# A change to a kernel

A Trainium2 kernel in raw Bass. Each change is traced through the code before it is run; then its result is given, and at the end why.

## The inputs

From the reference program:

~~~python
D_MODEL = 1024
BATCH = 1
SEQ = 256
DEPTH = 2
N_MIXERS = 2
N_RG_LAYERS = (DEPTH + 1) // 2
N_NSA_LAYERS = DEPTH // 2
RMS_EPS = 1e-6
D_FF = 4 * D_MODEL
D_RNN = D_MODEL
RG_BLOCKS = 4
RG_BLOCK_W = D_RNN // RG_BLOCKS
CONV_W = 4
RG_C = 8.0
N_HEADS = 16
HEAD_DIM = D_MODEL // N_HEADS
N_KV_GROUPS = 4
HEADS_PER_GROUP = N_HEADS // N_KV_GROUPS
CMP_LEN = 32
CMP_STRIDE = 16
CMP_RATIO = CMP_LEN // CMP_STRIDE
SLC_LEN = 64
N_SELECT = 16
WINDOW = 512
Q_BLOCK = 128
Q_COLS = N_HEADS * HEAD_DIM
KV_COLS = N_KV_GROUPS * HEAD_DIM
GATE_COLS = 3 * N_HEADS
NSA_IN_COLS = Q_COLS + 6 * KV_COLS + GATE_COLS
ALIBI_MAX = 8.0
NEG_INF = -1e30
FORCE_BONUS = 1e4
CHUNK = 64
N_A = DEPTH // 2
N_B = DEPTH - N_A
ALPHA = (2.0 * DEPTH) ** 0.25
BETA = (8.0 * DEPTH) ** -0.25
A_HEAD_DIM = 64
A_HEADS = D_MODEL // A_HEAD_DIM
LORA_W = 64
LORA_A = 64
LORA_G = 128
GN_EPS = 64e-5
B_HEAD_DIM = 64
B_HEADS = D_MODEL // (2 * B_HEAD_DIM)
SUBLN_EPS = 1e-5
REL_BUCKETS = 32
REL_MAX_DIST = 128
def setup_inputs(seed=0):
    out = dict(first_inputs(seed))
    for name, value in second_inputs(seed + 1).items():
        if name != "x":
            out[name + "_2"] = value
    return out
def setup_inputs(seed=0):
    import zlib
    import numpy as np
    out = dict(_drawn_inputs(seed))
    spreads = {}
    factors = {'norm_mix': 4.052,
     'norm_final': 2.861,
     'rg_b_a': 8.0,
     'rg_b_x': 8.0,
     'nsa_b_gate': 51.377,
     'nsa_pe_k': 60.474,
     'nsa_pe_v': 39.862,
     'a_w1_2': 5.345,
     'a_w2_2': 5.247,
     'a_a0_2': 6.697,
     'a_lnx_g_2': 16.612,
     'a_lnx_b_2': 44.118,
     'b_lam_2': 3.976,
     'b_subln_g_2': 5.523,
     'norm_ffn': 3.864}
    for name, (base, spread) in spreads.items():
        noise = np.random.default_rng([zlib.crc32(name.encode()), seed]).standard_normal(out[name].shape)
        drawn = base * np.exp(spread * noise) if base else spread * noise
        out[name] = __import__('jax').numpy.asarray(drawn.astype(out[name].dtype))
    for name, factor in factors.items():
        out[name] = (out[name] * factor).astype(out[name].dtype)
    return out
~~~

## The kernel

This version passes the check below. Parts that the changes do not touch are left out, as marked.

~~~python
import math
from contextlib import ExitStack
import concourse.bass as bass
import numpy as np
from concourse import mybir
P = 128
D = 1024
T = 256
NC = D // P
FF = 4 * D
TILE = 4096
RING = 4
# ... lines 13 to 20 left out
DH = 64
CMP_LEN, CMP_STRIDE = 32, 16
NCMP = T // CMP_STRIDE - 1
CH = 64
NT = T // CH
LEVELS = 6
KAPPA = math.exp(-0.5)
# ... lines 28 to 37 stand in the diff
TILE_AT = {name: TILE_ORDER.index(name) for name in dict.fromkeys(TILE_ORDER)}
PARAM_COLS = [("norm_mix0", 8), ("norm_mix1", 8), ("norm_ffn0", 8), ("norm_ffn1", 8), ("norm_final", 8),
              ("conv_w", 32), ("conv_b", 8), ("b_a", 8), ("b_x", 8), ("lam", 8),
              ("w_gate", 8 * 48), ("b_gate", 48), ("pe", 2 * CMP_LEN), ("w2", 2 * DH),
              ("mu", 48), ("w0", 8), ("a0", 8), ("k_k", 8), ("k_a", 8), ("r_k", 8), ("lnx_g", 8), ("lnx_b", 8),
              ("da_lam", 4), ("subln_g", 1), ("rel_bias", 8), ("ln_g", 32), ("ln_b", 32)]
PARAM_AT, NPARAM = {}, 0
for _n, _w in PARAM_COLS:
    PARAM_AT[_n] = (NPARAM, _w)
# ... lines 47 to 51 left out
for _n, _w in CONST_COLS:
    CONST_AT[_n] = (NCONST, _w)
    NCONST += _w
def slope(h):
    return 2.0 ** (-8.0 * (h + 1) / HEADS)
TURN, NTURN = {}, 0
def _turns(name, n):
# ... lines 59 to 67 stand in the diff
        _turns(("score", _u), 2)
    if 1 <= _u <= 16:
# ... lines 70 to 72 left out
for _n, _w in [("nsa_o", 4), ("rms3", 1), ("rms4", 1),
               ("w_k", 4), ("w_h", 1), ("a_h", 1), ("w_z", 4), ("a_z", 4), ("kk", 4), ("g_h", 1), ("g_z", 4),
               ("w_r", 4), ("w_v", 4), ("bonus", 4), ("vt", 4), ("gram_b", 8), ("gram_l", 4), ("bt", 4),
# ... lines 76 to 82 left out
for _n, _w in [("gn_m", 4), ("gn_v", 4), ("rw_o", 4), ("ln0", 2), ("ln1", 2),
               ("da_q", 4), ("da_k", 4), ("da_v", 4), ("bias", 6)]:
# ... lines 85 to 93 left out
for _n, _w in [("subln", 4), ("da_o", 4), ("ln2", 2), ("ln3", 2)]:
    _turns(_n, _w)
def build(nc, weights, params, consts, t5, x_in, out):
# ... lines 97 to 103 left out
    with ctx:
# ... lines 105 to 118 left out
        psum = ctx.enter_context(nc.psum_tensor("psum", [P, 8, 512], f32))
# ... lines 120 to 125 left out
        RG_Y, RG_XC, RG_R, RG_I, RG_A, RG_U, RG_HY = 3, 4, 5, 6, 7, 8, 9
        rg_xp = work[:, 10:12, :].rearrange("p a f -> p (a f)")[:, 0:NC * (T + 3)].rearrange("p (c t) -> p c t", c=NC)
        NSA_Q, NSA_O = 2, 10
        nsa_k = work[:, 3, 0:1024].rearrange("p (b c t) -> p b c t", b=2, c=2)
        nsa_v = work[:, 3, 1024:2048].rearrange("p (k b g d) -> p k b g d", k=2, b=2, g=4)
        c_in = work[:, 5, 0:1024].rearrange("p (v c t) -> p v c t", v=2, c=2)
# ... lines 132 to 134 left out
        c_pT = work[:, 7, 1024:2048].rearrange("p (h c t) -> p h c t", h=2, c=2)
        nsa_s = work[:, 8, :].rearrange("p (u q b k) -> p u q b k", u=2, q=2, b=2)
        nsa_pT = work[:, 9, 0:1536].rearrange("p (u b t) -> p u b t", u=2, b=2)
        c_v = small[:, 0:256].rearrange("p (h c d) -> p h c d", h=2, c=2)
        c_hid = small[:, 256:256 + 4 * NCMP].rearrange("p (v n) -> p v n", v=2)
        c_k = small[:, 320:320 + 2 * NCMP]
# ... lines 141 to 143 left out
        SM_LAM, SM_SP = 564, 568
        RW_K, RW_B, RW_SIG, RW_LC, RW_G, RW_R, RW_V, RW_KK, RW_P, RW_TMP = 2, 3, 4, 5, 6, 7, 8, 9, 12, 13
        RW_T1, RW_LM, RW_X, RW_VT, RW_BT, RW_KT = 2, 3, 4, 5, 7, 9
        RW_YO, RW_TMP2, RW_RSTD = 2, 3, 12
# ... lines 148 to 158 left out
        DA_Q, DA_K, DA_O, DA_SQ, DA_RSTD = 2, 3, 9, 10, 11
# ... lines 160 to 167 left out
        def sig(name):
            if name not in sems:
                sems[name] = ctx.enter_context(nc.semaphore(name))
            return sems[name]
# ... lines 172 to 179 left out
        def col(name, i=0, n=1):
            at, w = PARAM_AT[name]
            return par[:, at + i:at + i + n]
# ... lines 183 to 185 left out
        def buf(i, n=1):
            return work[:, i:i + n, :].rearrange("p a f -> p (a f)")
        def chunks(i):
            return work[:, i, :].rearrange("p (c t) -> p c t", c=NC)
        def view(ap, pattern):
            return bass.AP(ap.tensor, ap.offset, [list(ap.ap[0])] + [list(d) for d in pattern])
        def bank(q, n=512):
            return psum[:, q % 8, 0:n]
        def bank2(q, a=2):
            return psum[:, q % 8, :].rearrange("p (a t) -> p a t", a=a)
        def read_out(eng, q):
            eng.wait_ge(bank_taken[q % 8], q // 8 + 1)
# ... lines 198 to 202 left out
            def done(self, ins, name):
                self.n[name] = self.n.get(name, 0) + 1
                self.last = name
                ins.then_inc(sig(name), 1)
            def taken(self, ins, q):
                self.last = f"bank_taken{q % 8}"
                self.n[self.last] = q // 8 + 1
                ins.then_inc(bank_taken[q % 8], 1)
            def settle(self):
                self.eng.wait_ge(sig(self.last), self.n[self.last])
        block = ctx.enter_context(nc.Block())
        @block.sync
        def _(sp):
            sp.dma_start(x[:, :, :], x_in).then_inc(x_loaded, 16)
            sp.dma_start(par[:, :], params).then_inc(params_in, 16)
            sp.dma_start(con[:, :], consts).then_inc(sig("consts_in"), 16)
            sp.dma_start(t5_onehot, t5).then_inc(sig("t5_in"), 16)
            for n in range(RING):
                sp.dma_start(ring[:, n, :], weights[n, :, :]).then_inc(slot_full[n], 16)
            with sp.Fori(1, NTILES // RING) as turn:
# ... lines 223 to 229 stand in the diff
        def _(pe):
            mm = nc.tensor.matmul
            def open_bank(q):
                if q >= 8:
                    pe.wait_ge(bank_taken[q % 8], q // 8)
# ... lines 235 to 256 stand in the diff
                        last.then_inc(bank_filled, 1)
                last.then_inc(slot_used[n % RING], 1)
                add_nothing(bank(q + 1)[:, T:T + 1]).then_inc(bank_filled, 1)
# ... lines 260 to 262 left out
            def project_tokens(name, q, src):
# ... lines 264 to 279 left out
            def mlp(layer, q):
# ... lines 281 to 285 left out
                with pe.Fori(0, FBLOCKS) as i:
                    for m in range(4):
                        for k in range(NC):
                            if m == 0 and k % 2 == 0:
                                pe.wait_ge(sig("weights_split"), i * 8 + (splits0 + k // 2 + 1))
                                pe.wait_ge(sig("acts_split"), 4 * layer + k // 2 + 1)
# ... lines 292 to 294 left out
                    for m in range(4):
                        pe.wait_ge(sig("weights_split"), i * 8 + (splits0 + 4 + m + 1))
                        pe.wait_ge(sig("up_split"), i * 4 + (32 * layer + m + 1))
                        for o in range(NC):
# ... lines 299 to 304 stand in the diff
            pe.wait_ge(sig("zeroed"), 1)
# ... lines 306 to 315 stand in the diff
                for g in range(2):
                    q = TURN["rg_gates"] + 2 * blk + g
                    open_bank(q)
                    for m in range(2):
                        for k in range(2):
                            at = ((g * 4 + blk) * 2 + k) * 256 + m * P
                            last = mm(bank2(q)[:, m, :], w[:, at:at + P], chunks(RG_XC)[:, 2 * blk + k, :],
                                      start=(k == 0), stop=(k == 1))
                    if (blk, g) != (3, 1):
# ... lines 325 to 341 stand in the diff
            for kv in range(2):
                pe.wait_ge(sig("c_blocks"), kv + 1)
                for l in range(CMP_LEN):
                    for hf in range(2):
                        last = mm(psum[half(hf), q % 8, kv * 32:kv * 32 + 2 * NCMP],
                                  w[half(hf), (kv * CMP_LEN + l) * DH:(kv * CMP_LEN + l + 1) * DH],
                                  c_blocks[half(hf), kv, l, :], start=(l == 0), stop=(l == CMP_LEN - 1))
            last.then_inc(slot_used[TILE_AT["nsa_w1"] % RING], 1)
            add_nothing(bank(q)[:, 32:33]).then_inc(bank_filled, 1)
            q = TURN["gate"]
            open_bank(q)
            for th in range(2):
                for k in range(NC):
# ... lines 355 to 362 stand in the diff
            for hf in range(2):
                last = mm(psum[half(hf), q % 8, 0:2 * NCMP], col("w2", 0, DH)[half(hf), :],
                          c_hid[half(hf), 0, :], start=True, stop=True)
            last.then_inc(bank_filled, 1)
            for hf in range(2):
                q = TURN["c_v"] + hf
                open_bank(q)
                for c in range(2):
                    for i in range(4):
                        last = mm(psum[32 * i:32 * i + NCMP, q % 8, c * DH:c * DH + DH],
# ... lines 373 to 378 stand in the diff
                q = TURN["c_score"] + hf
                open_bank(q)
                for th in range(2):
                    for j in range(8):
                        at = (th * 8 + j) * 16
# ... lines 384 to 390 stand in the diff
                q = TURN["c_pT"] + hf
# ... lines 392 to 446 left out
            read_out(pe, TURN[("pv", 7)])
            project("nsa_o0", TURN["nsa_o"], chunks(NSA_O))
# ... lines 449 to 457 stand in the diff
                              start=(k == 0), stop=(k == NC - 1))
                last.then_inc(bank_filled, 1)
            def lora_down(q0, w, at, rows, hid, hid_turn, last_of_tile=False):
                read_out(pe, hid_turn)
                for m in range(NC):
# ... lines 463 to 465 left out
                    last = mm(bank2(q)[:, m % 2, :], w[rows, at + m * P:at + m * P + P], hid,
# ... lines 467 to 472 left out
            def head_sums(q0, src, ready=None, counts=None):
                for i in range(4):
                    q = q0 + i
                    if ready:
                        pe.wait_ge(sig(ready), counts[i])
                    open_bank(q)
                    mm(bank(q), cst("mean_head"), src[:, i * 512:i * 512 + 512],
                       start=True, stop=True).then_inc(bank_filled, 1)
            def per_unit(q, c0, fn, width):
                open_bank(q)
                for c in range(c0, c0 + 512 // (NT * width)):
                    for tc in range(NT):
                        for hf in range(2):
                            at = ((c - c0) * NT + tc) * width
                            lhsT, rhs = fn(half(hf), c, tc)
# ... lines 488 to 494 stand in the diff
            lora_up(TURN["a_h"], w, 512, 64, slice(64, 128), mixes[0], 3)
            lora_down(TURN["w_z"], w, 2048, slice(0, 64), lora_h[0:64, 0, :], TURN["w_h"])
            lora_down(TURN["a_z"], w, 2048, slice(64, 128), lora_h[64:128, 0, :], TURN["a_h"])
# ... lines 498 to 506 stand in the diff
                return lambda hf, c, tc: (src[hf, c, tc * CH:tc * CH + CH], cst("diag")[hf, :])
            read_out(pe, TURN["w_v"] + 3)
            for i in range(4):
                per_unit(TURN["vt"] + i, 2 * i, swap(chunks(RW_V)), CH)
# ... lines 511 to 547 left out
            for tc in range(NT):
# ... lines 549 to 562 left out
                read_out(pe, q)
                heads(q + 1, [lambda hf, c: (rw_y[hf, c, tc, :], rw_g[hf, c, :])])
                read_out(pe, q + 1)
# ... lines 566 to 570 left out
                                  lambda hf, c: (units(RW_KT)[hf, c, tc, :], units(RW_VT)[hf, c, tc, :])])
# ... lines 572 to 588 stand in the diff
            project_tokens("da_v0", TURN["da_v"], x)
# ... lines 590 to 596 left out
            read_out(pe, TURN["da_v"] + 3)
# ... lines 598 to 624 left out
            for i in range(4):
                q = TURN["subln"] + i
                pe.wait_ge(sig("da_sq"), i + 1)
# ... lines 628 to 640 stand in the diff
            done, settle = own.done, own.settle
            A = nc.scalar.activation
            def filled(q):
# ... lines 644 to 657 stand in the diff
                def split(i, j, quarter):
# ... lines 659 to 661 left out
                    f = slice(1024 * quarter, 1024 * quarter + 1024)
                    A(w_split[:, j % 2, 0, f], ring[:, n % RING, f], ACT.Copy).then_inc(sig("weights_high"), 1)
                split_acts(layer, src)
                with act.Fori(0, FBLOCKS // 2) as i:
                    for b in range(2):
                        for quarter in range(4):
                            split(i, 2 * b, quarter)
                        for m in range(4):
                            if m == 0:
                                act.wait_ge(sig("down_done"), i * 2 + ((FBLOCKS + 1) * layer + b + 1))
# ... lines 672 to 676 left out
                            A(up_split[:, 0, m, :], up_sq[:, m, :], ACT.Copy).then_inc(sig("up_high"), 1)
            q = TURN["tv"]
            filled(q)
            taken(A(tv_rows[0:8, :], psum[0:8, q % 8, 0:384], ACT.Copy), q)
            act.wait_ge(x_loaded, 16)
            square_norm()
            act.wait_ge(sig("sp_abs"), 1)
            done(A(small[:, SM_SP:SM_SP + 8], small[:, SM_SP:SM_SP + 8], ACT.Exp, scale=-1.0), "sp_exp")
            root_norm(1)
            act.wait_ge(sig("conv_padded"), 1)
            for i in range(4):
# ... lines 688 to 697 stand in the diff
                    filled(q)
                    for m in range(2):
                        c = 2 * blk + m
                        ins = A(chunks(dst)[:, c, :], bank2(q)[:, m, :], ACT.Sigmoid, bias=col(bias, c))
# ... lines 702 to 704 left out
            for i in range(2):
                for c in range(4 * i, 4 * i + 4):
                    A(chunks(RG_A)[:, c, :], chunks(RG_R)[:, c, :], ACT.Exp, scale=small[:, SM_SP + 16 + c:SM_SP + 17 + c])
                    ins = A(chunks(RG_U)[:, c, :], chunks(RG_R)[:, c, :], ACT.Tanh,
                            scale=small[:, SM_SP + 8 + c:SM_SP + 9 + c])
                done(ins, "rg_decay")
            for i in range(2):
# ... lines 712 to 749 stand in the diff
                taken(A(nsa_v[:, i, :, :, :].rearrange("p b g d -> p (b g d)"), bank(q), ACT.Copy), q)
            for i in range(2):
                q = TURN["c_pT"] + i
                filled(q)
                taken(A(c_pT[:, i, :, :].rearrange("p c t -> p (c t)"), bank(q), ACT.Copy), q)
            for u in range(17):
# ... lines 756 to 764 left out
                if u >= 1:
# ... lines 766 to 771 left out
                    for br in range(2):
# ... lines 773 to 784 stand in the diff
                filled(q)
                taken(A(chunks(RW_K)[:, 2 * i:2 * i + 2, :], bank2(q), ACT.Copy), q)
# ... lines 787 to 791 left out
            taken(A(lora_h[64:128, 0, :], psum[64:128, q % 8, 0:T], ACT.Copy), q)
# ... lines 793 to 839 left out
            for tc in range(NT):
# ... lines 841 to 846 left out
                taken(A(chunks(RW_YO)[:, :, tc * CH:tc * CH + CH],
                       bank(q + 2).rearrange("p (c i) -> p c i", c=NC), ACT.Copy), q + 2)
            for i in range(4):
                s = slice(i * 512, i * 512 + 512)
                read_out(act, TURN["gn_m"] + i)
                done(A(buf(RW_TMP2)[:, s], buf(RW_YO)[:, s], ACT.Square), "gn_sq")
            for i in range(4):
                s = slice(i * 512, i * 512 + 512)
# ... lines 855 to 862 stand in the diff
            layer_norm(2)
            for i in range(4):
                q = TURN["da_q"] + i
                filled(q)
                taken(A(chunks(DA_Q)[:, 2 * i:2 * i + 2, :], bank2(q), ACT.Copy, scale=DH ** -0.5), q)
            for i in range(4):
                q = TURN["da_k"] + i
                filled(q)
                taken(A(chunks(DA_K)[:, 2 * i:2 * i + 2, :], bank2(q), ACT.Copy), q)
# ... lines 872 to 907 left out
        def _(dve):
# ... lines 909 to 911 left out
            def filled(q):
                dve.wait_ge(bank_filled, q + 1)
            def step(ins):
                done(ins, "vector_step")
            def recip_norm(q, eps):
                filled(q)
                taken(V.tensor_scalar(stat[:, 0, 0:T], bank(q, T), eps, None, ALU.add), q)
                settle()
                done(V.reciprocal(stat[:, 0, 0:T], stat[:, 0, 0:T]), "norm_recip")
            def rms_norm(q, n, g, dst):
                recip_norm(q, RMS_EPS)
                dve.wait_ge(sig("norm_rstd"), n)
# ... lines 924 to 934 stand in the diff
                    step(V.scalar_tensor_tensor(x[:, c, :], x[:, c, :], col("ln_g", (n - 1) * 8 + c),
                                                stat[:, 0, 0:T], ALU.mult, ALU.mult))
                settle()
# ... lines 938 to 944 stand in the diff
                    filled(q)
                    xs = x[:, 2 * i:2 * i + 2, :]
                    if scale is None:
                        taken(V.tensor_tensor(xs, xs, bank2(q), ALU.add), q)
                    else:
                        taken(V.scalar_tensor_tensor(xs, xs, scale, bank2(q), ALU.mult, ALU.add), q)
            def mlp(layer, scale=None):
                n0 = TILE_AT[f"mlp{layer}"]
                src = h if scale is None else x
                def split(i, j, quarter):
                    n = n0 + j
                    dve.wait_ge(sig("weights_high"), i * 16 + (64 * layer + 4 * j + quarter + 1))
                    f = slice(1024 * quarter, 1024 * quarter + 1024)
                    V.tensor_tensor(w_split[:, j % 2, 1, f], ring[:, n % RING, f],
                                    w_split[:, j % 2, 0, f].bitcast(f32),
                                    ALU.subtract).then_inc(sig("weights_split"), 1)
                    if quarter == 3:
                        V.memset(small[:, 639:640], 0.0).then_inc(slot_used[n % RING], 1)
                for k in range(4):
                    dve.wait_ge(sig("acts_high"), 4 * layer + k + 1)
# ... lines 965 to 967 left out
                with dve.Fori(0, FBLOCKS // 2) as i:
                    for b in range(2):
                        for quarter in range(4):
                            split(i, 2 * b, quarter)
                        for m in range(4):
# ... lines 973 to 978 left out
                            V.tensor_tensor(up_split[:, 1, m, :], up_sq[:, m, :], up_split[:, 0, m, :].bitcast(f32),
                                            ALU.subtract).then_inc(sig("up_split"), 1)
                dve.wait_ge(sig("down_done"), (FBLOCKS + 1) * (layer + 1))
                for b in range(4):
                    xs, acc = x[:, 2 * b:2 * b + 2, :], psum[:, b, :].rearrange("p (a t) -> p a t", a=2)
                    if scale is None:
# ... lines 985 to 991 stand in the diff
            dve.wait_ge(x_loaded, 16)
            sp, sp8, nsp8 = (small[:, SM_SP + 8 * i:SM_SP + 8 * i + 8] for i in range(3))
            s1, s2, s3, s4 = (small[:, SM_SP + 24 + 8 * i:SM_SP + 32 + 8 * i] for i in range(4))
            step(V.tensor_scalar(s4, col("lam", 0, 8), -1.0, None, ALU.mult))
            settle()
            done(V.tensor_tensor(sp, col("lam", 0, 8), s4, ALU.max), "sp_abs")
            dve.wait_ge(sig("sp_exp"), 1)
            step(V.tensor_scalar(s1, sp, 2.0, None, ALU.add))
# ... lines 1000 to 1042 left out
            for i in range(2):
                s = slice(i * 1024, i * 1024 + 1024)
# ... lines 1045 to 1047 left out
                for c in range(4 * i, 4 * i + 4):
                    ins = V.tensor_tensor_scan(chunks(RG_HY)[:, c, :], chunks(RG_A)[:, c, :], chunks(RG_U)[:, c, :],
# ... lines 1050 to 1055 stand in the diff
            dve.wait_ge(sig("tv_stored"), 16)
            mlp(0)
            lam = view(col("da_lam"), [[2, 2]])[0:64, :]
            done(V.tensor_tensor(small[0:64, SM_LAM:SM_LAM + 2], lam, view(col("da_lam", 1), [[2, 2]])[0:64, :],
                                 ALU.mult), "lam_prod")
            read_out(dve, TURN["lam"])
            nlam = small[:, SM_NLAM:SM_NLAM + 1]
            step(V.tensor_tensor(nlam, small[:, SM_LAM + 1:SM_LAM + 2], small[:, SM_LAM:SM_LAM + 1], ALU.subtract))
# ... lines 1064 to 1067 left out
            for kv in range(2):
                read_out(dve, TURN["c_in"] + kv)
                for c in range(2):
                    src = view(c_in[:, kv, c, :], [[1, CMP_LEN], [CMP_STRIDE, NCMP]])
# ... lines 1072 to 1156 left out
            rms_norm(TURN["rms4"], 5, "norm_final", x)
            settle()
            step(V.tensor_tensor(h[:, :, 1:T], x[:, :, 0:T - 1], x[:, :, 1:T], ALU.subtract))
            step(V.tensor_scalar(h[:, :, 0:1], x[:, :, 0:1], -1.0, None, ALU.mult))
            settle()
            def mix(i, dst):
# ... lines 1163 to 1169 stand in the diff
            mix(4, 0)
            filled(TURN["w_h"])
            mix(5, 1)
            read_out(dve, TURN["w_k"] + 3)
            for c in range(NC):
                ins = V.tensor_scalar(chunks(RW_KK)[:, c, :], chunks(RW_K)[:, c, :], col("k_k", c), None, ALU.mult)
# ... lines 1176 to 1277 left out
            for i in range(4):
                q = TURN["gn_m"] + i
                filled(q)
                y = buf(RW_YO)[:, 512 * i:512 * i + 512]
                taken(V.tensor_tensor(y, y, bank(q), ALU.subtract), q)
            for i in range(4):
                q = TURN["gn_v"] + i
                filled(q)
                r = buf(RW_RSTD)[:, 512 * i:512 * i + 512]
                taken(V.tensor_scalar(r, bank(q), GN_EPS, None, ALU.add), q)
                settle()
# ... lines 1289 to 1305 stand in the diff
            layer_norm(TURN["ln1"], 2)
            for i in range(6):
# ... lines 1308 to 1365 left out
        def _(pool):
# ... lines 1367 to 1381 left out
            for l in range(1, LEVELS):
                if l > 1:
                    pool.wait_ge(bank_filled, TURN[("inv_t", l - 1)] + 4)
# ... lines 1385 to 1391 stand in the diff
def _tiles(w):
    return [w[:, i * 512:i * 512 + 512].reshape(8, P, 512).transpose(1, 0, 2).reshape(P, TILE)
            for i in range(w.shape[1] // 512)]
def _down(w):
    return [w[i * 512:i * 512 + 512].reshape(4, P, D).transpose(1, 0, 2).reshape(P, TILE)
            for i in range(w.shape[0] // 512)]
def _mlp(up, down):
    return [t for pair in zip(_tiles(up), _down(down)) for t in pair]
# ... lines 1400 to 1407 left out
def _consts():
# ... lines 1409 to 1439 left out
    return np.concatenate([np.asarray(c[name], np.float32).reshape(P, w) for name, w in CONST_COLS], 1), t5
# ... lines 1441 to 1449 stand in the diff
    kv = [w[:, D + b * 256:D + b * 256 + 256] for b in range(6)]
# ... lines 1451 to 1458 stand in the diff
    lora = [i[n][0].reshape(8, P, -1).transpose(1, 0, 2).reshape(P, -1) for n in ("a_w1_2", "a_a1_2", "a_g1_2")]
    lora += [np.concatenate([i["a_w2_2"][0], i["a_a2_2"][0]], 0), i["a_g2_2"][0]]
    t.append(np.concatenate(lora, 1))
    t += _tiles(i["a_w_r_2"][0]) + _tiles(i["a_w_v_2"][0]) + _tiles(i["a_w_o_2"][0])
    t += _mlp(i["mlp_w1_2"][0], i["mlp_w2_2"][0])
    t += _tiles(i["b_w_q_2"][0]) + _tiles(i["b_w_kv_2"]) + _tiles(i["b_w_o_2"][0])
# ... lines 1465 to 1487 left out
    return np.concatenate([np.asarray(v[name]).reshape(P, w) for name, w in PARAM_COLS], 1)
# ... lines 1489 to 1502 left out
~~~

## The check

Each version is built for the chip and then run in the instruction-level simulator with its race detector on. The run must end, and the outputs must be finite and agree with the reference within bounds. A version can fail by a data race, a semaphore race, a deadlock, NaN or inf, wrong values, a read of memory that it has not written, or a refusal by the build. The simulator fills memory that was never written with NaN and refuses most reads of bytes that still belong to an earlier tile.

## Change 1, to the kernel above

~~~diff
--- before.py
+++ after.py
@@ -28,10 +28,10 @@
 MASKED = 1e30
 FBLOCKS = FF // 512
 MLP_TILES = 2 * FBLOCKS
-NORMED_AT = (2, 4, 6, 8)
+NORMED_AT = (4, 12, 20, 28)
 TILE_ORDER = (
-    ["rg_x0", "rg_x1", "rg_y0", "rg_y1", "rg_gates", "rg_o0", "rg_o1"] + ["mlp0"] * MLP_TILES
-    + ["nsa_c", "nsa_w1", "nsa_q0", "nsa_q1", "nsa_k", "nsa_v", "nsa_o0", "nsa_o1"] + ["mlp1"] * MLP_TILES
+    ["rg_x0", "rg_x1", "rg_gates", "rg_y0", "rg_y1", "rg_o0", "rg_o1"] + ["mlp0"] * MLP_TILES
+    + ["nsa_c", "nsa_q0", "nsa_q1", "nsa_w1", "nsa_k", "nsa_v", "nsa_o0", "nsa_o1"] + ["mlp1"] * MLP_TILES
     + ["rw_k0", "rw_k1", "rw_lora", "rw_r0", "rw_r1", "rw_v0", "rw_v1", "rw_o0", "rw_o1"] + ["mlp2"] * MLP_TILES
     + ["da_q0", "da_q1", "da_k0", "da_k1", "da_v0", "da_v1", "da_o0", "da_o1"] + ["mlp3"] * MLP_TILES)
 NTILES = len(TILE_ORDER)
@@ -59,9 +59,9 @@
     global NTURN
     TURN[name] = NTURN
     NTURN += n
-for _n, _w in [("tv", 1), ("rms0", 1), ("rg_x", 4), ("rg_y", 4), ("rg_gates", 8), ("rg_o", 4), ("rms1", 1),
-               ("lam", 1), ("rms2", 1), ("c_in", 2), ("c_hid", 1),
-               ("gate", 1), ("q", 4), ("c_k", 1), ("c_v", 2), ("c_score", 2), ("k", 2), ("v", 2), ("c_pT", 2)]:
+for _n, _w in [("tv", 1), ("rms0", 1), ("rg_x", 4), ("rg_gates", 8), ("rg_y", 4), ("rg_o", 4), ("rms1", 1),
+               ("lam", 1), ("rms2", 1), ("c_in", 2), ("q", 4), ("c_hid", 1),
+               ("gate", 1), ("c_k", 1), ("c_v", 2), ("k", 2), ("c_score", 2), ("v", 2), ("c_pT", 2)]:
     _turns(_n, _w)
 for _u in range(18):
     if _u < 16:
@@ -223,7 +223,7 @@
                 for n in range(RING):
                     sp.wait_ge(slot_used[n], turn * 1)
                     sp.dma_start(ring[:, n, :], weights[turn * RING + n, :, :]).then_inc(slot_full[n], 16)
-            sp.wait_ge(sig("out_ready"), 1)
+            sp.wait_ge(sig("out_ready"), 4)
             sp.dma_start(out, h[:, :, :]).then_inc(sig("out_stored"), 16)
             sp.wait_ge(sig("out_stored"), 16)
         @block.tensor
@@ -235,22 +235,27 @@
             def tile_in(n):
                 pe.wait_ge(slot_full[n % RING], 16 * (n // RING + 1))
                 return ring[:, n % RING, :]
-            def norm_mean(q, src, ready=None, count=0):
-                if ready:
-                    pe.wait_ge(sig(ready), count)
+            def norm_mean(q, src, ready=None, n=0, turns=None, added=0):
                 open_bank(q)
                 for c in range(NC):
+                    if c % 2 == 0:
+                        if ready:
+                            pe.wait_ge(sig(ready), 4 * (n - 1) + c // 2 + 1)
+                        elif turns is not None:
+                            read_out(pe, turns + c // 2)
+                        else:
+                            pe.wait_ge(sig("mlp_added"), 4 * added + c // 2 + 1)
                     last = mm(bank(q, T), cst("mean_d"), src[:, c, :], start=(c == 0), stop=(c == NC - 1))
                 last.then_inc(bank_filled, 1)
-            def project(name, q, src, ready=None, count=0):
-                if ready:
-                    pe.wait_ge(sig(ready), count)
+            def project(name, q, src, ready=None, count=0, part=2):
                 n = TILE_AT[name]
                 w = tile_in(n)
                 for m in range(4):
                     if m % 2 == 0:
                         open_bank(q + m // 2)
                     for k in range(NC):
+                        if ready and m == 0 and k % part == 0:
+                            pe.wait_ge(sig(ready), count + k // part + 1)
                         last = mm(bank2(q + m // 2)[:, m % 2, :], w[:, k * 512 + m * P:k * 512 + m * P + P],
                                   src[:, k, :], start=(k == 0), stop=(k == NC - 1))
                     if m == 1:
@@ -299,6 +304,9 @@
                             last = product(psum[:, o // 2, (o % 2) * T:(o % 2) * T + T], w_split[:, 1, :, :],
                                            m * D + o * P, up_split, m, False, True, skip_group_check=True)
                     last.then_inc(sig("down_done"), 1)
+            def after_mlp(layer, q):
+                if q % 8 < 4:
+                    pe.wait_ge(sig("mlp_added"), 4 * layer + q % 8 + 1)
             pe.wait_ge(params_in, 16)
             pe.wait_ge(sig("consts_in"), 16)
             pe.wait_ge(sig("t5_in"), 16)
@@ -306,10 +314,8 @@
             mm(psum[0:8, TURN["tv"] % 8, 0:384], col("rel_bias", 0, 8)[0:32, :], t5_onehot,
                start=True, stop=True).then_inc(bank_filled, 1)
             norm_mean(TURN["rms0"], chunks(0), "norm_sq", 1)
-            project("rg_x0", TURN["rg_x"], h, "normed", 1)
+            project("rg_x0", TURN["rg_x"], h, "normed", 0)
             project("rg_x1", TURN["rg_x"] + 2, h)
-            project("rg_y0", TURN["rg_y"], h)
-            project("rg_y1", TURN["rg_y"] + 2, h)
             w = tile_in(TILE_AT["rg_gates"])
             for blk in range(4):
                 pe.wait_ge(sig("conv_done"), blk + 1)
@@ -325,17 +331,23 @@
                         last.then_inc(bank_filled, 1)
             last.then_inc(slot_used[TILE_AT["rg_gates"] % RING], 1)
             add_nothing(bank(q)[:, T:T + 1]).then_inc(bank_filled, 1)
-            project("rg_o0", TURN["rg_o"], chunks(RG_HY), "rg_hy", 2)
+            project("rg_y0", TURN["rg_y"], h)
+            project("rg_y1", TURN["rg_y"] + 2, h)
+            project("rg_o0", TURN["rg_o"], chunks(RG_HY), "rg_hy", 0, 4)
             project("rg_o1", TURN["rg_o"] + 2, chunks(RG_HY))
             norm_mean(TURN["rms1"], chunks(0), "norm_sq", 2)
             mlp(0, TURN["rms1"])
             q = TURN["lam"]
             open_bank(q)
+            after_mlp(0, q)
             pe.wait_ge(sig("lam_prod"), 1)
             mm(bank(q, 2), cst("mean_d", slice(0, 64)), small[0:64, SM_LAM:SM_LAM + 2],
                start=True, stop=True).then_inc(bank_filled, 1)
+            after_mlp(0, TURN["rms2"])
             norm_mean(TURN["rms2"], chunks(0), "norm_sq", 3)
-            project("nsa_c", TURN["c_in"], h, "normed", 3)
+            project("nsa_c", TURN["c_in"], h, "normed", 8)
+            project("nsa_q0", TURN["q"], h)
+            project("nsa_q1", TURN["q"] + 2, h)
             w = tile_in(TILE_AT["nsa_w1"])
             q = TURN["c_hid"]
             open_bank(q)
@@ -355,8 +367,6 @@
                     last = mm(bank(q)[:, th * 48:th * 48 + 48], h[:, k, th * P:th * P + P],
                               col("w_gate", k * 48, 48), start=(k == 0), stop=(k == NC - 1))
             last.then_inc(bank_filled, 1)
-            project("nsa_q0", TURN["q"], h)
-            project("nsa_q1", TURN["q"] + 2, h)
             read_out(pe, TURN["c_hid"])
             q = TURN["c_k"]
             open_bank(q)
@@ -373,6 +383,7 @@
                                   c_hid[half(hf), 1, c * NCMP:(c + 1) * NCMP], col("w2", DH, DH)[half(hf), :],
                                   start=True, stop=True)
                 last.then_inc(bank_filled, 1)
+            project("nsa_k", TURN["k"], h)
             read_out(pe, TURN["q"] + 3)
             read_out(pe, TURN["c_v"] + 1)
             for hf in range(2):
@@ -384,7 +395,6 @@
                         last = mm(bank(q)[:, at:at + NCMP], chunks(NSA_Q)[half(hf), j, th * P:th * P + P],
                                   c_k[half(hf), (j // 4) * NCMP:(j // 4 + 1) * NCMP], start=True, stop=True)
                 last.then_inc(bank_filled, 1)
-            project("nsa_k", TURN["k"], h)
             project_tokens("nsa_v", TURN["v"], h)
             pe.wait_ge(sig("c_probs"), 1)
             for hf in range(2):
@@ -449,9 +459,10 @@
             project("nsa_o1", TURN["nsa_o"] + 2, chunks(NSA_O))
             norm_mean(TURN["rms3"], chunks(0), "norm_sq", 4)
             mlp(1, TURN["rms3"])
+            after_mlp(1, TURN["rms4"])
             norm_mean(TURN["rms4"], chunks(0), "norm_sq", 5)
             def lora_up(q, w, at, n, out_rows, src, ready):
-                pe.wait_ge(sig("mixed"), ready)
+                pe.wait_ge(sig("mixed"), 4 * ready)
                 open_bank(q)
                 for k in range(NC):
                     last = mm(psum[out_rows, q % 8, 0:T], w[:, at + k * n:at + k * n + n], src[:, k, :],
@@ -488,7 +499,7 @@
                             last = mm(psum[half(hf), q % 8, at:at + width], lhsT, rhs, start=True, stop=True)
                 last.then_inc(bank_filled, 1)
             mixes = [chunks(0), chunks(1)]
-            project("rw_k0", TURN["w_k"], mixes[0], "mixed", 1)
+            project("rw_k0", TURN["w_k"], mixes[0], "mixed", 0)
             project("rw_k1", TURN["w_k"] + 2, mixes[0])
             w = tile_in(TILE_AT["rw_lora"])
             lora_up(TURN["w_h"], w, 0, 64, slice(0, 64), mixes[1], 2)
@@ -498,9 +509,9 @@
             head_sums(TURN["kk"], buf(RW_TMP), "kk_sq", [1, 1, 2, 2])
             lora_up(TURN["g_h"], w, 1024, 128, slice(0, 128), mixes[1], 4)
             lora_down(TURN["g_z"], w, 3072, slice(0, 128), lora_h[:, 1, :], TURN["g_h"], last_of_tile=True)
-            project("rw_r0", TURN["w_r"], mixes[0], "mixed", 5)
+            project("rw_r0", TURN["w_r"], mixes[0], "mixed", 16)
             project("rw_r1", TURN["w_r"] + 2, mixes[0])
-            project("rw_v0", TURN["w_v"], mixes[1], "mixed", 6)
+            project("rw_v0", TURN["w_v"], mixes[1], "mixed", 20)
             project("rw_v1", TURN["w_v"] + 2, mixes[1])
             head_sums(TURN["bonus"], buf(RW_TMP), "rk_prod", [1, 1, 1, 1])
             def swap(src):
@@ -572,17 +583,16 @@
             read_out(pe, TURN[("wkv", NT - 1)] + 2)
             head_sums(TURN["gn_m"], buf(RW_YO))
             head_sums(TURN["gn_v"], buf(RW_TMP2), "gn_sq", [1, 2, 3, 4])
-            project("rw_o0", TURN["rw_o"], chunks(RW_YO), "rw_out", 1)
+            project("rw_o0", TURN["rw_o"], chunks(RW_YO), "rw_out", 0)
             project("rw_o1", TURN["rw_o"] + 2, chunks(RW_YO))
-            def layer_norm(q, n):
-                norm_mean(q, x)
+            def layer_norm(q, n, **residual):
+                norm_mean(q, x, **residual)
                 norm_mean(q + 1, chunks(0), "norm_sq", 5 + n)
-            read_out(pe, TURN["rw_o"] + 3)
-            layer_norm(TURN["ln0"], 1)
+            layer_norm(TURN["ln0"], 1, turns=TURN["rw_o"])
             mlp(2, TURN["ln0"] + 1)
-            pe.wait_ge(sig("mlp_added"), 3)
-            layer_norm(TURN["ln1"], 2)
-            project("da_q0", TURN["da_q"], x, "normed", 7)
+            after_mlp(2, TURN["ln1"])
+            layer_norm(TURN["ln1"], 2, added=2)
+            project("da_q0", TURN["da_q"], x, "normed", 24)
             project("da_q1", TURN["da_q"] + 2, x)
             project("da_k0", TURN["da_k"], x)
             project("da_k1", TURN["da_k"] + 2, x)
@@ -628,13 +638,12 @@
                 open_bank(q)
                 mm(bank(q), cst("mean_d"), buf(DA_SQ)[:, i * 512:i * 512 + 512],
                    start=True, stop=True).then_inc(bank_filled, 1)
-            project("da_o0", TURN["da_o"], chunks(DA_O), "da_out", 4)
+            project("da_o0", TURN["da_o"], chunks(DA_O), "da_out", 0)
             project("da_o1", TURN["da_o"] + 2, chunks(DA_O))
-            read_out(pe, TURN["da_o"] + 3)
-            layer_norm(TURN["ln2"], 3)
+            layer_norm(TURN["ln2"], 3, turns=TURN["da_o"])
             mlp(3, TURN["ln2"] + 1)
-            pe.wait_ge(sig("mlp_added"), 4)
-            layer_norm(TURN["ln3"], 4)
+            after_mlp(3, TURN["ln3"])
+            layer_norm(TURN["ln3"], 4, added=3)
         @block.scalar
         def _(act):
             own = Count(act)
@@ -644,14 +653,24 @@
                 act.wait_ge(bank_filled, q + 1)
             def taken(ins, q):
                 own.taken(ins, q)
-            def square_norm():
-                done(A(chunks(0), x[:, :, :], ACT.Square), "norm_sq")
+            def square_norm(turns=None, added=None, centred=None):
+                for i in range(4):
+                    if turns is not None:
+                        read_out(act, turns + i)
+                    if added is not None:
+                        act.wait_ge(sig("mlp_added"), 4 * added + i + 1)
+                    if centred is not None:
+                        if i < 3:
+                            act.wait_ge(sig("centred"), 3 * (centred - 1) + i + 1)
+                        else:
+                            read_out(act, TURN[f"ln{centred - 1}"])
+                    done(A(chunks(0)[:, 2 * i:2 * i + 2, :], x[:, 2 * i:2 * i + 2, :], ACT.Square), "norm_sq")
             def root_norm(n):
                 act.wait_ge(sig("norm_recip"), n)
                 done(A(stat[:, 0, 0:T], stat[:, 0, 0:T], ACT.Sqrt), "norm_rstd")
             def split_acts(layer, src):
-                act.wait_ge(sig("normed"), NORMED_AT[layer])
                 for k in range(4):
+                    act.wait_ge(sig("normed"), NORMED_AT[layer] + k + 1)
                     done(A(act_split[:, 0, 2 * k:2 * k + 2, :], src[:, 2 * k:2 * k + 2, :], ACT.Copy), "acts_high")
             def mlp(layer, src):
                 n0 = TILE_AT[f"mlp{layer}"]
@@ -688,10 +707,6 @@
                 q = TURN["rg_x"] + i
                 filled(q)
                 taken(A(rg_xp[:, 2 * i:2 * i + 2, 3:3 + T], bank2(q), ACT.Copy), q)
-            for i in range(4):
-                q = TURN["rg_y"] + i
-                filled(q)
-                taken(A(chunks(RG_Y)[:, 2 * i:2 * i + 2, :], bank2(q), ACT.Gelu_apprx_tanh), q)
             for blk in range(4):
                 for g, (dst, bias) in enumerate(((RG_R, "b_a"), (RG_I, "b_x"))):
                     q = TURN["rg_gates"] + 2 * blk + g
@@ -712,38 +727,40 @@
                 act.wait_ge(sig("rg_sq"), i + 1)
                 u = buf(RG_U)[:, i * 1024:i * 1024 + 1024]
                 done(A(u, u, ACT.Sqrt), "rg_root")
-            read_out(act, TURN["rg_o"] + 3)
-            square_norm()
+            for i in range(4):
+                q = TURN["rg_y"] + i
+                filled(q)
+                taken(A(chunks(RG_Y)[:, 2 * i:2 * i + 2, :], bank2(q), ACT.Gelu_apprx_tanh), q)
+            square_norm(turns=TURN["rg_o"])
             root_norm(2)
             act.wait_ge(sig("tv_stored"), 16)
             mlp(0, h)
             q = TURN["lam"]
             filled(q)
             taken(A(small[:, SM_LAM:SM_LAM + 2], bank(q, 2), ACT.Exp, scale=float(D)), q)
-            act.wait_ge(sig("mlp_added"), 1)
-            square_norm()
+            square_norm(added=0)
             root_norm(3)
             for kv in range(2):
                 q = TURN["c_in"] + kv
                 filled(q)
                 ins = A(c_in[:, kv, :, :], bank2(q), ACT.Copy)
                 taken(ins, q)
+            for i in range(4):
+                q = TURN["q"] + i
+                filled(q)
+                taken(A(chunks(NSA_Q)[:, 2 * i:2 * i + 2, :], bank2(q), ACT.Copy, scale=DH ** -0.5), q)
             q = TURN["c_hid"]
             filled(q)
             A(c_hid[:, 0, :], bank(q)[:, 0:2 * NCMP], ACT.Gelu_apprx_tanh)
             taken(A(c_hid[:, 1, :], bank(q)[:, 32:32 + 2 * NCMP], ACT.Gelu_apprx_tanh), q)
             read_out(act, TURN["gate"])
             done(A(small[:, 352:448], small[:, 352:448], ACT.Sigmoid), "gates_done")
-            for i in range(4):
-                q = TURN["q"] + i
-                filled(q)
-                taken(A(chunks(NSA_Q)[:, 2 * i:2 * i + 2, :], bank2(q), ACT.Copy, scale=DH ** -0.5), q)
+            for i in range(2):
+                q = TURN["k"] + i
+                filled(q)
+                taken(A(nsa_k[:, i, :, :], bank2(q), ACT.Copy), q)
             act.wait_ge(sig("c_logits"), 1)
             done(A(c_s, c_s, ACT.Exp), "c_exp")
-            for i in range(2):
-                q = TURN["k"] + i
-                filled(q)
-                taken(A(nsa_k[:, i, :, :], bank2(q), ACT.Copy), q)
             for i in range(2):
                 q = TURN["v"] + i
                 filled(q)
@@ -773,12 +790,10 @@
                         q = TURN[("pT", v)] + br
                         filled(q)
                         taken(A(nsa_pT[:, v % 2, br, :], bank(q, 384), ACT.Copy), q)
-            read_out(act, TURN["nsa_o"] + 3)
-            square_norm()
+            square_norm(turns=TURN["nsa_o"])
             root_norm(4)
             mlp(1, h)
-            act.wait_ge(sig("mlp_added"), 2)
-            square_norm()
+            square_norm(added=1)
             root_norm(5)
             for i in range(4):
                 q = TURN["w_k"] + i
@@ -855,8 +870,7 @@
                 act.wait_ge(sig("gn_recip"), i + 1)
                 done(A(buf(RW_RSTD)[:, s], buf(RW_RSTD)[:, s], ACT.Sqrt), "gn_rstd")
             def layer_norm(n):
-                read_out(act, TURN[f"ln{n - 1}"])
-                square_norm()
+                square_norm(centred=n)
                 root_norm(5 + n)
             layer_norm(1)
             mlp(2, x)
@@ -924,11 +938,16 @@
                 for c in range(NC):
                     ins = V.scalar_tensor_tensor(dst[:, c, :], x[:, c, :], col(g, c), stat[:, 0, 0:T],
                                                  ALU.mult, ALU.mult)
-                done(ins, "normed")
+                    if c % 2:
+                        done(ins, "normed")
             def layer_norm(q, n, last=False):
                 filled(q)
-                taken(V.tensor_tensor(x[:, :, :], x[:, :, :], view(bank(q, T), [[0, NC], [1, T]]),
-                                      ALU.subtract), q)
+                for i in range(4):
+                    xs = x[:, 2 * i:2 * i + 2, :]
+                    ins = V.tensor_tensor(xs, xs, view(bank(q, T), [[0, 2], [1, T]]), ALU.subtract)
+                    if i < 3:
+                        done(ins, "centred")
+                taken(ins, q)
                 recip_norm(q + 1, LN_EPS)
                 dve.wait_ge(sig("norm_rstd"), 5 + n)
                 for c in range(NC):
@@ -938,7 +957,8 @@
                 for c in range(NC):
                     ins = V.tensor_scalar((h if last else x)[:, c, :], x[:, c, :], col("ln_b", (n - 1) * 8 + c),
                                           None, ALU.add)
-                done(ins, "out_ready" if last else "normed")
+                    if c % 2:
+                        done(ins, "out_ready" if last else "normed")
             def residual(name, scale=None):
                 for i in range(4):
                     q = TURN[name] + i
@@ -985,7 +1005,7 @@
                         ins = V.tensor_tensor(xs, xs, acc, ALU.add)
                     else:
                         ins = V.scalar_tensor_tensor(xs, xs, scale, acc, ALU.mult, ALU.add)
-                done(ins, "mlp_added")
+                    done(ins, "mlp_added")
             done(V.memset(zeros[:, :], 0.0), "zeroed")
             done(V.memset(rg_xp[:, :, 0:3], 0.0), "conv_padded")
             dve.wait_ge(params_in, 16)
@@ -1050,6 +1070,9 @@
                                                0.0, ALU.mult, ALU.add)
                 step(ins)
                 settle()
+            for i in range(2):
+                s = slice(i * 1024, i * 1024 + 1024)
+                read_out(dve, TURN["rg_y"] + 2 * i + 1)
                 done(V.tensor_tensor(buf(RG_HY)[:, s], buf(RG_HY)[:, s], buf(RG_Y)[:, s], ALU.mult), "rg_hy")
             residual("rg_o")
             rms_norm(TURN["rms1"], 2, "norm_ffn0", h)
@@ -1163,7 +1186,8 @@
                 for c in range(NC):
                     ins = V.scalar_tensor_tensor(chunks(dst)[:, c, :], h[:, c, :], col("mu", 8 * i + c), x[:, c, :],
                                                  ALU.mult, ALU.add)
-                done(ins, "mixed")
+                    if c % 2:
+                        done(ins, "mixed")
             mix(2, 0)
             mix(1, 1)
             filled(TURN["w_k"] + 3)
@@ -1289,17 +1313,18 @@
                 done(V.reciprocal(r, r), "gn_recip")
             for i in range(4):
                 s = slice(512 * i, 512 * i + 512)
+                y = buf(RW_YO)[:, s]
                 dve.wait_ge(sig("gn_rstd"), i + 1)
-                step(V.tensor_tensor(buf(RW_YO)[:, s], buf(RW_YO)[:, s], buf(RW_RSTD)[:, s], ALU.mult))
-            settle()
-            for c in range(NC):
-                y = chunks(RW_YO)[:, c, :]
-                ins = V.tensor_scalar(y, y, col("lnx_g", c), col("lnx_b", c), ALU.mult, ALU.add)
-            step(ins)
-            settle()
-            step(V.tensor_tensor(buf(RW_YO), buf(RW_YO), buf(RW_V), ALU.add))
-            settle()
-            done(V.tensor_tensor(buf(RW_YO), buf(RW_YO), buf(RW_G), ALU.mult), "rw_out")
+                step(V.tensor_tensor(y, y, buf(RW_RSTD)[:, s], ALU.mult))
+                settle()
+                for c in (2 * i, 2 * i + 1):
+                    yc = chunks(RW_YO)[:, c, :]
+                    ins = V.tensor_scalar(yc, yc, col("lnx_g", c), col("lnx_b", c), ALU.mult, ALU.add)
+                step(ins)
+                settle()
+                step(V.tensor_tensor(y, y, buf(RW_V)[:, s], ALU.add))
+                settle()
+                done(V.tensor_tensor(y, y, buf(RW_G)[:, s], ALU.mult), "rw_out")
             residual("rw_o", ALPHA)
             layer_norm(TURN["ln0"], 1)
             mlp(2, ALPHA)
@@ -1385,7 +1410,7 @@
                 m = cst("inv_mask")[:, l * CH:l * CH + CH]
                 nc.gpsimd.tensor_tensor(lm, gb_u[:, :, 0, :], view(m, [[0, 32], [1, CH]]),
                                         ALU.mult).then_inc(sig("inv_masked"), 1)
-            pool.wait_ge(sig("mlp_added"), 3)
+            pool.wait_ge(sig("mlp_added"), 12)
             for at, off, n in ((0, P, P), (P, 0, T)):
                 src = bass.AP(tv_dram.tensor, off, [[1, P], [384, 8], [1, n]])
                 pool.dma_start(da_flipped[:, :, at:at + n], src).then_inc(sig("bias_in"), 16)
@@ -1441,9 +1466,10 @@
 def _weights(i):
     t = []
     w = i["rg_w_in"][0]
-    t += _tiles(w[:, D:]) + _tiles(w[:, :D])
+    t += _tiles(w[:, D:])
     gates = np.stack([i["rg_w_a"][0], i["rg_w_x"][0]]).reshape(2, 4, 2, P, 256)
     t.append(gates.transpose(3, 0, 1, 2, 4).reshape(P, TILE))
+    t += _tiles(w[:, :D])
     t += _tiles(i["rg_w_out"][0]) + _mlp(i["mlp_w_up"][0], i["mlp_w_down"][0])
     w = i["nsa_w_in"][0]
     order = np.concatenate([np.arange(h * DH, h * DH + DH) for h in _head_order()])
@@ -1451,8 +1477,9 @@
     t += _tiles(np.concatenate([kv[0], kv[1]], 1))
     w1 = np.stack([i["nsa_w1_k"][0], i["nsa_w1_v"][0]]).reshape(2, CMP_LEN, DH, DH)
     w1 = w1.transpose(2, 0, 1, 3).reshape(DH, TILE)
+    t += _tiles(w[:, :D][:, order])
     t.append(np.concatenate([w1, w1], 0))
-    t += _tiles(w[:, :D][:, order]) + _tiles(np.concatenate([kv[2], kv[4]], 1))
+    t += _tiles(np.concatenate([kv[2], kv[4]], 1))
     t += _tiles(np.concatenate([kv[3], kv[5]], 1))
     t += _tiles(i["nsa_w_out"][0][order]) + _mlp(i["mlp_w_up"][1], i["mlp_w_down"][1])
     t += _tiles(i["a_w_k_2"][0])
~~~

### Trace

1. Hunks in order.
- `NORMED_AT` becomes (4, 12, 20, 28). `TILE_ORDER` moves rg_gates before rg_y and nsa_q before nsa_w1.
- The turn table moves rg_gates, q, k and so their PSUM banks.
- `out_ready` is awaited at 4.
- `norm_mean` and `project` wait piecewise. `after_mlp` is new.
- PE call order: gates before rg_y, q before w1, k before c_score. `rg_hy`, `mixed`, `rw_out`, `da_out` and `normed` get new bases.
- ACT: `square_norm` goes in four parts with three wait modes. `split_acts` waits per part. The gelu on rg_y, the q copy and the k copy move.
- DVE: `normed`, `out_ready`, `mlp_added`, `mixed` increment four times, `centred` is new, `rg_hy` moves to its own loop, and `rw_out` goes per 512 columns.
- Pool waits `mlp_added` 12. `_weights` is reordered.

2. Turns. tv 0, rms0 1, rg_x 2-5, rg_gates 6-13, rg_y 14-17, rg_o 18-21, rms1 22, lam 23, rms2 24, c_in 25-26, q 27-30, c_hid 31, gate 32, c_k 33, c_v 34-35, k 36-37, c_score 38-39, v 40-41, c_pT 42-43. `filled` compares one running count, so PE must fill in this order. Its calls run rg_x, gates, rg_y, rg_o, rms1, lam, rms2, c_in, q, c_hid, gate, c_k, c_v, k, c_score, v, c_pT: identical. Later turns keep their numbers, since the sums are unchanged.

3. Tiles. PE consumes rg_x0, x1, gates, y0, y1, o0, o1, and `_weights` appends x, gates, `w[:, :D]`, out. For nsa it appends c, q (2), w1, k, v, and PE takes them so. `w1` is computed before the q tiles but appended after them, and `w` is not overwritten. Tile 4 (y1) goes in slot 0 after rg_x0 releases it. The sync loop waits slots in the same order as they are freed.

4. Does the rg part deadlock? Gates turns 8-13 open banks 0-5, needing tv, rms0 and rg_x taken. ACT and DVE do that before the sigmoids. rg_y turns 14-17 use banks 6, 7, 0, 1 and need gates 6-9 taken; ACT takes these before decay and root. rg_o turns 18-21 need gates 10-13. ACT reaches the gelu after `rg_root`, which depends on DVE `rg_sq`, not on rg_y. DVE reads RG_Y only after its scans. No cycle among the printed lines.

5. RG_Y before use: `read_out(dve, TURN["rg_y"] + 2 * i + 1)` gives turns 15 and 17. Each ACT gelu covers two chunks and ACT is strict FIFO, so s = 0:1024 (chunks 0-3) is complete at turn 15. RG_HY was settled after each scan group. PE waits `rg_hy` with part 4: k=0 wants 1, k=4 wants 2, and each done covers four chunks.

6. Norm counts. `normed` is 4 per norm: rms0 0-4, rms1 4-8, rms2 8-12, rms3 12-16, rms4 16-20, ln0 20-24, ln1 24-28, ln2 28-32. `project` bases 0, 8 and 24 belong to rms0, rms2, ln1. `NORMED_AT[layer] + k + 1` gives 5-8, 13-16, 21-24, 29-32, the norms before each mlp. The last layer_norm gives `out_ready` 4, which sync awaits.

7. `norm_sq`. Call n gives 4(n-1)+1..4n; PE waits `4 * (n - 1) + c // 2 + 1`. ln n is call 5+n on both sides, ending at 36. Part i of the square covers exactly chunks 2i and 2i+1.

8. Is chunks(0) overwritten too early, now that the square starts at rg_o turn 18? Filling turn 18 means PE finished everything issued before it, and rg_o reads buffer 9. nsa_o reads 10. For ln, centring starts after `filled(q)`. The previous mean's readers have finished in each case.

9. x between DVE and the readers. Residual part i writes x chunks 2i, 2i+1 and takes turn i; ACT and PE wait for that very turn. After an mlp, b=0 gives 4·layer+1 and b=3 gives 4·layer+4. `square_norm(added=1)` waits 5..8, and PE with added=2 waits 9..12. Pool's 12 is the end of layer 2.

10. PSUM after the mlp. Down results occupy banks 0-3 and DVE reads bank b before `mlp_added` 4·layer+b+1. rms2 is turn 24, bank 0: `after_mlp(0, ...)` waits 1. Could c_in in bank 1 collide? rms2's mean has waited `norm_sq` 12, which follows `mlp_added` 4. lam is turn 23, bank 7, and `lam_prod` comes after the whole DVE mlp. rms4, ln1 and ln3 wait for their own bank through `after_mlp`. For ln1's second turn, the first square follows centring, which follows `filled(ln1)` and so all four additions.

11. Centring. DVE emits three `centred` and then `taken`. ACT waits 3(n-1)+1..3 and then the bank: n=1 gives 1, 2, 3; n=4 gives 10, 11, 12. PE may write bank q+1 while DVE still reads bank q: other bank, no collision. The subtract is complete before the scaling, since `norm_rstd` follows ACT's last wait. The own `last` in `settle` is then the latest taken, with a matching count.

12. NSA. c_v 35 uses bank 3 after q turn 27; k uses banks 4, 5 after q turns 28, 29; c_score uses banks 6, 7 after q 30 and c_hid 31; v uses banks 0, 1 after gate and c_k. ACT copies q before waiting c_hid, and k before `c_logits`; PE supplies k before c_score. Thus ACT does not hold the k copy behind logits. PE still has `read_out(pe, TURN["q"] + 3)` and `c_v + 1` before c_score. Placement: NSA_Q is buffer 2, nsa_k is in buffer 3, c_in in 5. c_blocks and c_s are on unprinted lines, so overlap with the earlier q or k copy cannot be confirmed there.

13. Mixes. Order mix(2,0), mix(1,1), third into 0, fourth into 1: lora_up waits 8, 12, 16; r waits 17-20, v 21-24. Consistent with six mixes of four.

14. rw_out. y is 512 columns, chunks 2i and 2i+1, with a settle between each dependent pair. `gn_rstd` i+1 follows ACT's square of the same columns. PE waits 1..4. `da_out` was awaited at 4; that each of the four increments covers chunks 2i, 2i+1 rests on lines left out, though subln has the same 512-column parts.

15. Operands stay on legal engines: DVE's new view reads one PSUM tensor and one SBUF tensor, ACT's squares are SBUF only. No allocation grows.

16. Weighing: counts, banks and order all agree. The riskiest new access is PE's early mean matmul into a bank that DVE may still be draining; `pe.wait_ge(sig("mlp_added"), 4 * layer + q % 8 + 1)` closes it. What remains is the unprinted layout and the `da_out` partition. The version is expected to pass.

Verdict before the run: it passes the check (chance of passing: 88 in 100).

### Result

The version passed the check.

## Why change 1 passed

A near version failed with a data race:

~~~text
RaceCondition: Single-core race (core 0)
WRITE(x) without proper synchronization with prior op READ(x) which is Activation instruction #548, but this WRITE is only synchronized with Activation instructions through #547.
Prior Instruction I-5806 : ACT Activation wait:S[normed]>=17 out=[dt.float32r@act_split_49_set:[[4096, 128], [1, 512]]] in=[dt.float32@x_set:[[2048, 128], [1, 512]], 0, 1, 0] func=ActivationFunctionType.Copy  update:S[acts_high]++1
[cut]
~~~

From that version to this one:

~~~diff
--- before.py
+++ after.py
@@ -29,5 +29,5 @@
 FBLOCKS = FF // 512
 MLP_TILES = 2 * FBLOCKS
-NORMED_AT = (4, 12, 16, 24)
+NORMED_AT = (4, 12, 20, 28)
 TILE_ORDER = (
     ["rg_x0", "rg_x1", "rg_gates", "rg_y0", "rg_y1", "rg_o0", "rg_o1"] + ["mlp0"] * MLP_TILES
@@ -593,5 +593,5 @@
             after_mlp(2, TURN["ln1"])
             layer_norm(TURN["ln1"], 2, added=2)
-            project("da_q0", TURN["da_q"], x, "normed", 20)
+            project("da_q0", TURN["da_q"], x, "normed", 24)
             project("da_q1", TURN["da_q"] + 2, x)
             project("da_k0", TURN["da_k"], x)
~~~

The place that could break most easily is the base count of a running semaphore. `rms_norm` and `layer_norm` share `normed`, and each norm but the last, which signals `out_ready`, now adds four. The fifth norm, `rms_norm(TURN["rms4"], 5, "norm_final", x)`, adds 17 to 20 although no MLP follows it directly. The norm `ln0` therefore adds 21 to 24, and `ln2` adds 29 to 32. `NORMED_AT = (4, 12, 20, 28)` with `NORMED_AT[layer] + k + 1` waits for exactly those.

The near version had 16 for layer 2. Its first `split_acts` copy waited for `S[normed]>=17`, which `rms4` had already met. ACT issues that copy straight after `root_norm`. The Vector engine waits only for `norm_rstd`, which the message shows as coverage through Activation #547, and then writes `x` while copy #548 may still read it. That write is likely the `ln_g` scaling in `layer_norm`; the message names the tensor and the reader, not the code line.

With 21 the copy starts only after the `ln_b` pass has written its chunks of `x`. The base in `project("da_q0", TURN["da_q"], x, "normed", 24)` is the same arithmetic: `ln1` adds 25 to 28, and a base of 20 waits for counts that `ln0` meets. No message shows that second fault on its own (not run). The deciding rule comes from the code: a wait protects data only if its count cannot be reached before that data's producer has run.

On a chip. No chip run of this version is shown, and a pass in the simulator leaves that open.

The trace in hindsight. The forecast was right. Step 6 decided it. It lists "rms4 16-20, ln0 20-24, ln1 24-28, ln2 28-32", derives the waits 21-24 and 29-32 for the last two MLPs, and places base 24 at `ln1`; the recount agrees. The weighing named the mean matmul into a bank that DVE may still be draining as the riskiest access, while the near version failed at the `normed` base that step 6 had closed.

Step 12 left open the overlap of c_blocks and c_s with the earlier q and k copies, and step 14 left open the column cut behind `da_out`. Both rested on left-out lines. The pass settles them for the simulator only.

To carry over. When one increment per stage becomes several on a semaphore that many stages share, recount every wait base over all the stages in order, including stages with no consumer of that kind, and check that each base equals the total before its own producer.
